# A change to a kernel

A Trainium2 kernel in raw Bass. Each change is traced through the code before it is run; then its result is given, and at the end why.

## The inputs

From the reference program:

~~~python
D_MODEL = 1024
BATCH = 1
SEQ = 2048
DEPTH = 2
N_MIXERS = 2
N_GLA = (DEPTH + 1) // 2
N_POOL = DEPTH // 2
GLA_HEADS = 4
GLA_KD = D_MODEL // 2
GLA_VD = D_MODEL
GLA_DK = GLA_KD // GLA_HEADS
GLA_DV = GLA_VD // GLA_HEADS
GLA_GATE_RANK = 16
GLA_GATE_NORMALIZER = 16.0
GLA_CHUNK = 64
GLA_IN = 2 * GLA_KD + 2 * GLA_VD + GLA_GATE_RANK
POOL_EXPAND = 2
POOL_WIDTH = POOL_EXPAND * D_MODEL
POOL_WINDOWS = (2, 4, 8, 16)
POOL_GROUPS = len(POOL_WINDOWS)
POOL_GW = POOL_WIDTH // POOL_GROUPS
DEEPNORM_ALPHA = (2.0 * DEPTH) ** 0.25
DEEPNORM_BETA = (8.0 * DEPTH) ** -0.25
LN_EPS = 1e-5
RMS_EPS = 1e-6
kernel_name = "gla_pool_interleaved_deepnorm"
_drawn_inputs = setup_inputs
def setup_inputs(seed: int = 0) -> dict:
    key = jax.random.key(seed)
    ks = jax.random.split(key, 16)
    f32 = jnp.float32
    nrm = lambda k, s, sc: (jax.random.normal(k, s, f32) * sc)
    return {
        "x": jax.random.normal(ks[0], (BATCH, SEQ, D_MODEL), f32),
        "gla_w_in": nrm(ks[1], (N_GLA, D_MODEL, GLA_IN), D_MODEL ** -0.5),
        "gla_w_gk": nrm(ks[2], (N_GLA, GLA_GATE_RANK, GLA_KD), GLA_GATE_RANK ** -0.5),
        "gla_b_gk": nrm(ks[3], (N_GLA, GLA_KD), 0.02),
        "gla_norm_w": 1.0 + nrm(ks[4], (N_GLA, GLA_DV), 0.02),
        "gla_w_out": nrm(ks[5], (N_GLA, GLA_VD, D_MODEL), GLA_VD ** -0.5 * DEEPNORM_BETA),
        "pool_w_in": nrm(ks[6], (N_POOL, D_MODEL, 2 * POOL_WIDTH), D_MODEL ** -0.5),
        "pool_w_grp": nrm(ks[7], (N_POOL, POOL_GROUPS, POOL_GW, POOL_GW), POOL_GW ** -0.5),
        "pool_b_grp": nrm(ks[8], (N_POOL, POOL_GROUPS, POOL_GW), 0.02),
        "pool_scale": 1.0 + nrm(ks[9], (N_POOL, POOL_WIDTH), 0.02),
        "pool_w_out": nrm(ks[10], (N_POOL, POOL_WIDTH, D_MODEL), POOL_WIDTH ** -0.5 * DEEPNORM_BETA),
        "ln_g": 1.0 + nrm(ks[11], (DEPTH, D_MODEL), 0.02),
        "ln_b": nrm(ks[12], (DEPTH, D_MODEL), 0.02),
    }
def setup_inputs(seed=0):
    import zlib
    import numpy as np
    out = dict(_drawn_inputs(seed))
    spreads = {}
    factors = {'gla_b_gk': 8.0, 'gla_norm_w': 8.0, 'pool_b_grp': 8.0, 'pool_scale': 8.0}
    for name, (base, spread) in spreads.items():
        noise = np.random.default_rng([zlib.crc32(name.encode()), seed]).standard_normal(out[name].shape)
        drawn = base * np.exp(spread * noise) if base else spread * noise
        out[name] = __import__('jax').numpy.asarray(drawn.astype(out[name].dtype))
    for name, factor in factors.items():
        out[name] = (out[name] * factor).astype(out[name].dtype)
    return out
~~~

## The kernel

This version passes the check below. Parts that the changes do not touch are left out, as marked.

~~~python
import concourse.bass as bass
from concourse import mybir
from contextlib import ExitStack
F32 = mybir.dt.float32
F32R = mybir.dt.float32r
I32 = mybir.dt.int32
ALU = mybir.AluOpType
ACT = mybir.ActivationFunctionType
ds = bass.ds
P = 128
SEQ = 2048
D = 1024
# ... lines 13 to 27 left out
GW = POOL_W // GROUPS
GT = GW // P
# ... lines 30 to 35 left out
PRODUCTS = 7
HALF_K = KT // 2
ORDER = (1, 5, 6, 2, 7, 3, 4)
DMA = 16
class Program:
    ROWS = 2
    QKV_LOADS = 5
    def __init__(self, nc, ctx, a):
        self.nc, self.at, self.a = nc, SBUF_START, a
        sems = lambda name, n: [ctx.enter_context(nc.semaphore(f"{name}{i}")) for i in range(n)]
# ... lines 46 to 75 left out
        self.out_hi_at, self.at = self.at, self.at + KT * D * 4
        self.out_lo_at = self.at
        self.out_raw = self.place("a_w_raw", [P, KT, D])
        self.out_loaded, self.ln_loaded = sems("out_loaded", KT // 2), sems("ln_loaded", 1)[0]
        self.at = self.ln_at
        self.b_hi, self.b_lo, self.b_raw = {}, {}, {}
        for j in ORDER:
# ... lines 83 to 88 left out
        self.qkv0_at = self.at
        self.place_qkv(0)
        self.qkv0_end, self.at = self.at, self.qkv0_at
        self.in_raw0 = self.place("in_raw0", [P, 2 * KT, P])
        self.in_end = self.at
# ... lines 94 to 99 stand in the diff
        self.qkv1_at = self.at = self.head_at + self.qkv0_end - self.qkv0_at
        self.place_qkv(1)
        self.qkv_end = self.at
        self.qkv_loaded = sems("qkv_loaded", 2)
        self.fused_stored, self.g_stored, self.x1_stored = (
            sems(n, 2) for n in ("fused_stored", "g_stored", "x1_stored"))
        self.mixed_stored = sems("mixed_stored", 1)[0]
        self.rows_at = SBUF_END - 4 * D * 4
        self.at = self.rows_at
        self.rows = [self.place(f"rows{s}", [P, D]) for s in range(self.ROWS)]
        self.rows_loaded = sems("rows_loaded", self.ROWS)
        self.at = self.rows_at + 2 * D * 4
        self.stage_a, self.stage_b = (self.place(f"m_stage_{n}", [P, 2, 2, P]) for n in "ab")
        self.stage_t = self.place("m_stage_t", [P, 4, 2, P])
        assert self.at <= SBUF_END
        self.mix_raw_at = self.rows_at - 2 * KT * P * 4
        self.at = self.mix_raw_at
        self.pair_raw0 = self.place("pair_raw0", [P, 2 * KT, P])
        self.pair_loaded = sems("pair_loaded", 2)
    def place(self, name, shape, dtype=F32):
        size = 4
        for n in shape[1:]:
            size *= n
        t = self.nc.alloc_sbuf_tensor_at(name, shape, dtype, offset=self.at)
        self.at += (size + 31) // 32 * 32
        return t
# ... lines 126 to 132 left out
    def load_x_pair(self, sp, raw, i):
        for b in range(2):
            sp.dma_start(raw[:, b * KT:(b + 1) * KT, :].rearrange("p (q k) t -> p q (k t)", q=2),
                         self.x_in[i // HALF_K, 2 * b:2 * b + 2, :, i % HALF_K, :].rearrange("q p n -> p q n")
                         ).then_inc(self.in_loaded[i % 2], DMA)
# ... lines 138 to 163 left out
def prepare(nc, p, a):
    IN, ROWS = 4, 2
# ... lines 166 to 169 left out
    PAIR_AT = 23
    OUT_LAG = 2
    p.at = p.in_end
    w_in = [p.place(f"p_in{s}", [P, GW]) for s in range(IN)]
    assert p.at == p.in_end + 2 * KT * P * 4
    w_grp = p.place("p_grp", [P, GT, GW])
# ... lines 176 to 185 stand in the diff
        def sem(name):
            held.append(nc.alloc_semaphore("p_" + name))
            return held[-1]
        in_loaded = [sem(f"in_loaded{s}") for s in range(IN)]
        rows_loaded = [sem(f"rows_loaded{s}") for s in range(ROWS)]
        stored = p.fused_stored
        grp_loaded = [sem(f"grp_loaded{c}") for c in range(GT)]
        b_loaded = {j: sem(f"b_loaded{j}") for j in V_LOADS}
        (g_hi, g_lo, turned, hi, lo, multiplied, copied, x_turned, x_copied, pool_done, ones_in, w_summed,
         b_summed, b_hi_done) = (
            sem(n) for n in ("g_hi", "g_lo", "turned", "hi", "lo", "multiplied", "copied", "x_turned", "x_copied",
                             "pool_done", "ones_in", "w_summed", "b_summed", "b_hi_done"))
# ... lines 198 to 221 left out
        with nc.Block() as block:
            @block.sync
            def _(sp):
                def load_in(n):
                    if n >= IN:
                        sp.wait_ge(turned, n - IN + 1)
                    sp.dma_start(w_in[n % IN][:], src_in[n % KT, :, n // KT * GW:(n // KT + 1) * GW]
                                 ).then_inc(in_loaded[n % IN], DMA)
# ... lines 230 to 244 left out
                def load_first_pair():
                    for s in range(2):
                        sp.wait_ge(p.x_in_stored[s], DMA)
                    p.load_x_pair(sp, p.in_raw0, 0)
                def load_grp(g):
                    for c in range(GT):
                        if g:
                            sp.wait_ge(g_lo, (g - 1) * GT + c + 1)
                        sp.dma_start(w_grp[:, c, :], src_grp[:, g, c, :]).then_inc(grp_loaded[c], DMA)
                def store(n):
                    sp.wait_ge(copied, n + 1)
                    sp.dma_start(p.w_fused[n // KT * GT:(n // KT + 1) * GT, :, n % KT, :].rearrange("m p c -> p m c"),
# ... lines 257 to 281 left out
            def _(pool):
# ... lines 283 to 307 left out
                r = p.in_raw0
                s1, s2, s3, s4 = p.sums
                a11, a12, a21, a22 = (r[:, q * HALF_K:(q + 1) * HALF_K, :] for q in range(4))
                pool.wait_ge(g_lo, GROUPS * GT)
                pool.wait_ge(p.in_loaded[0], 2 * DMA)
                nc.gpsimd.tensor_tensor(s1[:], a21, a22, ALU.add).then_inc(w_summed, 1)
                nc.gpsimd.tensor_tensor(s3[:], a11, a21, ALU.subtract).then_inc(w_summed, 1)
                pool.wait_ge(w_summed, 1)
                nc.gpsimd.tensor_tensor(s2[:], s1[:], a11, ALU.subtract).then_inc(w_summed, 1)
                pool.wait_ge(w_summed, 3)
                nc.gpsimd.tensor_tensor(s4[:], a12, s2[:], ALU.subtract)
            @block.tensor
            def _(pe):
                def turn(n):
                    pe.wait_ge(in_loaded[n % IN], (n // IN + 1) * DMA)
                    if n >= 2:
                        pe.wait_ge(lo, n - 1)
                    for c in range(GT):
# ... lines 326 to 338 left out
                for n in range(TILES):
# ... lines 340 to 344 left out
                    pe.wait_ge(lo, n + 1)
                    if n >= 2:
                        pe.wait_ge(copied, n - 1)
                    for c in range(GT):
                        if n % KT == 0:
                            pe.wait_ge(g_lo, g * GT + c + 1)
                        last = split_product(nc, out_ps[n % 2], t_hi[n % 2][:, c, :], t_lo[n % 2][:, c, :],
                                             grp_hi[g % 2][:, c, :], grp_lo[g % 2][:, c, :], c == 0, c == GT - 1)
                    last.then_inc(multiplied, 1)
            @block.scalar
            def _(act):
                def copy_out(n):
# ... lines 357 to 359 left out
                    nc.scalar.activation(out[n % 2][:], out_ps[n % 2], ACT.Copy).then_inc(copied, 1)
                def grp_part(g, c):
# ... lines 362 to 364 left out
                    nc.scalar.activation(grp_hi[g % 2][:, c, :], w_grp[:, c, :], ACT.Copy).then_inc(g_hi, 1)
                for n in range(TILES):
# ... lines 367 to 369 left out
                    nc.scalar.activation(t_hi[n % 2][:].rearrange("p c d -> p (c d)"), turned_ps[n % 2],
                                         ACT.Copy).then_inc(hi, 1)
                    if n >= OUT_LAG:
                        copy_out(n - OUT_LAG)
                    if n == 0:
                        for c in range(GT):
                            grp_part(0, c)
                    elif 0 <= n % KT - SPLIT_AT < GT and n // KT + 1 < GROUPS:
                        grp_part(n // KT + 1, n % KT - SPLIT_AT)
                    if x_tile(n) is not None:
                        t = x_tile(n)
                        act.wait_ge(x_turned, t + 1)
                        if t >= 2:
                            act.wait_ge(p.x_in_stored[t % 2], t // 2 * DMA)
                        nc.scalar.activation(x_out[t % 2][:], x_ps[t % 2], ACT.Copy).then_inc(x_copied, 1)
                    if n >= FIRST_PART:
# ... lines 386 to 391 stand in the diff
            def _(dve):
                def grp_part(g, c):
                    dve.wait_ge(g_hi, g * GT + c + 1)
                    nc.vector.tensor_tensor(grp_lo[g % 2][:, c, :], w_grp[:, c, :], grp_hi[g % 2][:, c, :].bitcast(F32),
                                            ALU.subtract).then_inc(g_lo, 1)
                for n in range(TILES):
                    dve.wait_ge(hi, n + 1)
                    nc.vector.tensor_tensor(t_lo[n % 2][:].rearrange("p c d -> p (c d)"), turned_ps[n % 2],
                                            t_hi[n % 2][:].rearrange("p c d -> p (c d)").bitcast(F32),
                                            ALU.subtract).then_inc(lo, 1)
                    if n == 0:
                        for c in range(GT):
                            grp_part(0, c)
                        constants(dve)
                    elif 0 <= n % KT - SPLIT_AT < GT and n // KT + 1 < GROUPS:
                        grp_part(n // KT + 1, n % KT - SPLIT_AT)
                    if n >= FIRST_PART:
                        j, rows = part(n)
# ... lines 410 to 415 stand in the diff
def project(nc, p, a):
    V_STEPS = NT // 2
    EPOCH = V_STEPS
    STEPS = 3 * EPOCH
    UNITS = (("g", 0), ("g", 1), ("qk", 0), ("qk", 1), ("g", 2), ("qk", 2), ("qk", 3), ("g", 3))
    STEP_OF = {unit: r for r, unit in enumerate(UNITS)}
    HALF = SEQ // 2
    HALF_CHUNKS = HALF // CHUNK
    POS = {j: n for n, j in enumerate(ORDER)}
# ... lines 425 to 447 left out
    p.at = p.in_end
    raws = [p.in_raw0, p.place("h_raw1", [P, 2 * KT, P])]
    s1, s2, s3, s4 = p.sums
    p.at = p.head_at
    e_q, e_k, sums = (p.place(f"h_{n}", [P, HALF]) for n in ("e_q", "e_k", "sums"))
    rank = p.place("h_rank", [RANK_ROWS, HALF], F32R)
    alt_at = p.at
# ... lines 455 to 462 stand in the diff
        p.at = at
        w_lo[j] = p.place(f"h_w_lo{j}", [P, HALF_K, P], F32R)
    g_at = p.at
    g_main = p.place("h_g_main", [P, 4, BLK])
    u2 = p.place("h_u2", [P, BLK])
# ... lines 468 to 471 left out
    assert p.at <= SBUF_END
    p.at = p.head_at
    rank_w = p.place("h_rank_w", [P, KT, RANK_ROWS], F32R)
    p.at = p.head_at
    v_out = [p.place(f"h_v_out{s}", [P, 2, D]) for s in range(2)]
    assert p.at == alt_at
    g_alt = p.place("h_g_alt", [P, 4, BLK])
    p.at = alt_at
    terms = p.place("h_terms", [P, 4, BLK])
    p.at = g_at
    rows = p.place("h_rows", [P, D])
    x_out = p.place("h_x_out", [P, KT, P])
    p.at = p.qkv_end
# ... lines 485 to 489 left out
    def sem(name):
        held.append(nc.alloc_semaphore("h_" + name))
        return held[-1]
    pair_loaded, g_stored = p.in_loaded, p.g_stored
    q_stored, k_stored, kn_stored = p.q_stored, p.k_stored, p.kn_stored
# ... lines 495 to 506 stand in the diff
            "silu", "normed"))
    w_src = a["gla_w_in"][0].rearrange("(k p) c -> p k c", p=P)
    N1, N2 = slice(0, BLK), slice(BLK, HALF)
    MAIN, ALT = 0, 1
    def kind(i):
# ... lines 512 to 537 left out
    def weights_ready(i, j):
        if j in (1, 2, 4) or i == 0:
            return pair_loaded[i % 2], 2 * (i // 2 + 1) * DMA
        return w_summed, 4 * (i - 1) + {5: 1, 6: 2, 7: 3, 3: 4}[j]
# ... lines 542 to 561 left out
    with nc.Block() as block:
        @block.sync
        def _(sp):
# ... lines 565 to 571 left out
            def load_x(e, n):
                sp.wait_ge(product_mm, 7 * (e * EPOCH - 1) + n + 1)
                sp.dma_start(x_raw[ORDER[n]][:], p.x_in[e - 1, (0, 1, 3, 7, 4, 5, 6)[ORDER[n] - 1]]
# ... lines 575 to 596 left out
            def store_v(i, b):
                if b:
                    sp.wait_ge(u3_added, i + 1)
                    sp.wait_ge(c21_copied, i + 1)
                else:
                    sp.wait_ge(c11_copied, i + 1)
# ... lines 603 to 626 left out
            def load_columns():
                with nc.allow_non_contiguous_dma(reason="small parameter vectors as columns"):
                    for dst, src in ((p.b_gk, a["gla_b_gk"][0].rearrange("(h d) -> d h", d=P)),
# ... lines 630 to 632 left out
                        sp.dma_start(dst[:], src).then_inc(columns, DMA)
# ... lines 634 to 638 left out
            with nc.allow_non_contiguous_dma(reason="16 columns of the gates' first factor"):
                sp.dma_start(rank_raw[:], w_src[:, :, 2 * KD + 2 * VD:2 * KD + 2 * VD + GATE_RANK]
                             ).then_inc(rank_loaded, DMA)
            for i in range(STEPS):
                e = i // EPOCH + 1
                for n in range(-1, PRODUCTS - 1):
# ... lines 645 to 652 left out
                    if n == 0 and i + 2 < STEPS:
                        sp.wait_ge(w_lo_done, parts_to(i, PRODUCTS - 1))
                        sp.wait_ge(w_hi_done, PRODUCTS * (i + 1))
                        if i:
                            sp.wait_ge(w_summed, 4 * i)
# ... lines 658 to 689 left out
                    if i == STEPS - 1 and n == 0:
                        sp.wait_ge(w_lo_done, parts_to(i, PRODUCTS - 1))
                        sp.wait_ge(w_summed, 4 * i)
# ... lines 693 to 700 left out
                    if i == STEPS - 1 and n >= 1:
                        sp.wait_ge(product_mm, PRODUCTS * i + n + 1)
# ... lines 703 to 707 left out
        def _(pe):
            def free(i, j):
                o = i - 2
                if j == 1 and o >= 0:
                    if kind(o) == "v":
                        pe.wait_ge(c11_copied, o + 1)
# ... lines 714 to 719 left out
                elif j in (6, 2):
                    pe.wait_ge(seeded, i + 1)
                elif j == 7:
                    pe.wait_ge(u2_copied, i + 1)
                elif j == 3:
                    pe.wait_ge(p5_copied, i + 1)
                elif j == 4:
                    pe.wait_ge(u3_added, i + 1)
            def product(i, n):
                j = ORDER[n]
                e = i // EPOCH
                if native(i, n):
                    pe.wait_ge(w_hi_done, PRODUCTS * i + n + 1)
                    pe.wait_ge(x_loaded[n], e * DMA)
                else:
                    pe.wait_ge(w_lo_done, parts_to(i, n))
                    if e and i % EPOCH == 0 or native(i - 1, n):
                        pe.wait_ge(x_lo_done, turns_to(e, n))
                if n == 0 and i < 2:
                    nc.tensor.matmul(bank(i, 6), w_hi[1][:, 0, :], x_hi[1][:, 0, :], start=True, stop=True)
                free(i, j)
                opens = j in (1, 5)
                for k in range(HALF_K):
                    if native(i, n):
                        last = nc.tensor.matmul(shaped(i, bank(i, j)), w_raw[j][:, k, :], moving(i, x_raw[j], k),
                                                start=opens and k == 0, stop=k == HALF_K - 1, skip_group_check=True)
                        continue
                    last = split_product(nc, shaped(i, bank(i, j)), w_hi[j][:, k, :], w_lo[j][:, k, :],
                                         moving(i, x_hi[j], k), moving(i, x_lo[j], k), opens and k == 0, k == HALF_K - 1)
                last.then_inc(product_mm, 1)
            def rank_rows(i):
                half = i // EPOCH - 1
                pe.wait_ge(rank_lo, 3 * (half + 1))
                pe.wait_ge(x_lo_done, turns_to(half + 1, POS[2]))
                if half:
                    pe.wait_ge(kn_copied, 2 * HEADS * half)
                for n, parts in enumerate((((1, 0), (2, HALF_K)), ((1, 0), (5, 0), (3, HALF_K)))):
                    count = 0
                    for j, first in parts:
                        if j in (5, 3):
                            pe.wait_ge(x_lo_done, turns_to(half + 1, POS[j]))
# ... lines 761 to 802 left out
        def _(act):
            def hi_part(i, n):
                if i >= STEPS:
                    return
                act.wait_ge(*weights_ready(i, ORDER[n]))
                if i:
                    act.wait_ge(product_mm, PRODUCTS * (i - 1) + n + 1)
                parts = w_raw if native(i, n) else w_hi
                nc.scalar.activation(parts[ORDER[n]][:], weights(i, ORDER[n]), ACT.Copy).then_inc(w_hi_done, 1)
            def turn_hi(e, n):
                j = ORDER[n]
                act.wait_ge(x_loaded[n], e * DMA)
                act.wait_ge(product_mm, PRODUCTS * (e * EPOCH - 1) + n + 1)
                nc.scalar.activation(x_hi[j][:], x_raw[j][:], ACT.Copy).then_inc(x_hi_done, 1)
# ... lines 817 to 826 left out
            def seed(i):
                o = i - 2
                act.wait_ge(product_mm, PRODUCTS * i + 1)
                if o >= 0:
                    if kind(o) == "v":
                        act.wait_ge(c21_copied, o + 1)
# ... lines 833 to 836 left out
                nc.scalar.activation(bank(i, 6), bank(i, 1), ACT.Copy).then_inc(seeded, 1)
            def copy_u2(i):
                act.wait_ge(product_mm, PRODUCTS * i + POS[6] + 1)
# ... lines 840 to 855 left out
                nc.scalar.activation(dst, bank(i, 6), ACT.Copy).then_inc(u2_copied, 1)
            def copy_p5(i):
                act.wait_ge(product_mm, PRODUCTS * i + POS[5] + 1)
# ... lines 859 to 871 left out
                nc.scalar.activation(dst, bank(i, 5), ACT.Copy).then_inc(p5_copied, 1)
            def copy_c11(i):
                act.wait_ge(product_mm, PRODUCTS * i + POS[2] + 1)
                nc.scalar.activation(v_out[i % 2][:, 0, N1], bank(i, 2), ACT.Copy).then_inc(c11_copied, 1)
            def copy_c21(i):
                act.wait_ge(product_mm, PRODUCTS * i + POS[4] + 1)
                nc.scalar.activation(v_out[i % 2][:, 1, N1], bank(i, 4), ACT.Copy).then_inc(c21_copied, 1)
            def copy_x(u):
# ... lines 880 to 882 left out
                nc.scalar.activation(x_out[:].rearrange("p k t -> p (k t)"), gk_ps, ACT.Copy).then_inc(x_copied, 1)
            def rank_parts(half):
# ... lines 885 to 890 left out
                for r in range(3):
                    nc.scalar.activation(rank_w[:, :, r * PAIR_ROWS:r * PAIR_ROWS + GATE_RANK], rank_raw[:], ACT.Copy
                                         ).then_inc(rank_hi, 1)
            def rank_round(half):
                for n in range(2):
# ... lines 896 to 898 left out
                    nc.scalar.activation(rank[:, n * BLK:(n + 1) * BLK], p.ps[0:RANK_ROWS, 6 + n, :], ACT.Copy
                                         ).then_inc(rank_rounded, 1)
            def gk_part(m):
                act.wait_ge(gk_loaded, (m + 1) * (RANK_ROWS // GATE_RANK) * DMA)
                act.wait_ge(gk_mm, 2 * m)
                nc.scalar.activation(w_gk[:], w_gk_raw[:], ACT.Copy).then_inc(gk_hi, 1)
            def log_abs(m):
# ... lines 906 to 908 left out
                act.wait_ge(columns, 4 * DMA)
# ... lines 910 to 925 left out
            def copy_keys(m):
# ... lines 927 to 929 left out
                for n in range(2):
                    act.wait_ge(turned, 2 * m + n + 1)
                    nc.scalar.activation(kn_of(m)[:, n, :], p.ps[:, 6 + n, :], ACT.Copy).then_inc(kn_copied, 1)
            def silu_of(m):
                i, g = step_of("g", m), gates(m)
                nc.scalar.preload_act_table_set("silu_and_others")
                act.wait_ge(product_mm, PRODUCTS * (i + 1))
# ... lines 937 to 948 left out
            def last_silu(part):
                i = STEPS - 1
                if part == 0:
                    nc.scalar.preload_act_table_set("silu_and_others")
                    act.wait_ge(product_mm, PRODUCTS * i + POS[2] + 1)
                    nc.scalar.activation(g_main[:, 0, :], bank(i, 1), ACT.Silu).then_inc(silu, 1)
                elif part == 1:
                    act.wait_ge(u3_added, i + 1)
                    nc.scalar.activation(g_main[:, 3, :], g_main[:, 3, :], ACT.Silu)
                else:
                    act.wait_ge(c12_added, i + 1)
# ... lines 960 to 966 stand in the diff
                    if n == -1:
                        if 1 <= i <= V_STEPS:
                            copy_c21(i - 1)
                        if i % EPOCH == 1 and i > V_STEPS:
                            rank_round(i // EPOCH - 1)
                    elif n == 0:
# ... lines 973 to 1010 left out
        def _(pool):
            def sums_read(i, j):
                if native(i - 1, POS[j]):
                    pool.wait_ge(w_hi_done, PRODUCTS * (i - 1) + POS[j] + 1)
                else:
                    pool.wait_ge(w_lo_done, parts_to(i - 1, POS[j]))
            def weight_sums(i):
# ... lines 1018 to 1020 left out
                nc.gpsimd.tensor_tensor(s1[:], a21, a22, ALU.add).then_inc(w_summed, 1)
                pool.wait_ge(w_summed, 4 * (i - 1) + 1)
                sums_read(i, 6)
                nc.gpsimd.tensor_tensor(s2[:], s1[:], a11, ALU.subtract).then_inc(w_summed, 1)
                sums_read(i, 7)
                nc.gpsimd.tensor_tensor(s3[:], a11, a21, ALU.subtract).then_inc(w_summed, 1)
                sums_read(i, 3)
                pool.wait_ge(w_summed, 4 * (i - 1) + 2)
                nc.gpsimd.tensor_tensor(s4[:], a12, s2[:], ALU.subtract).then_inc(w_summed, 1)
# ... lines 1030 to 1032 left out
        def _(dve):
            def lo_part(i, n):
                if i >= STEPS or native(i, n):
                    return
                j = ORDER[n]
                dve.wait_ge(w_hi_done, PRODUCTS * i + n + 1)
                nc.vector.tensor_tensor(w_lo[j][:], weights(i, j), w_hi[j][:].bitcast(F32), ALU.subtract
                                        ).then_inc(w_lo_done, 1)
            def turn_lo(e, n):
                j = ORDER[n]
                dve.wait_ge(x_hi_done, turns_to(e, n))
                if n in NATIVE:
                    dve.wait_ge(product_mm, PRODUCTS * e * EPOCH + n + 1)
                nc.vector.tensor_tensor(x_lo[j][:], x_raw[j][:], x_hi[j][:].bitcast(F32), ALU.subtract
                                        ).then_inc(x_lo_done, 1)
            def add_u3(i):
# ... lines 1049 to 1052 left out
                dve.wait_ge(product_mm, PRODUCTS * i + POS[7] + 1)
                dve.wait_ge(p5_copied, i + 1)
                nc.vector.tensor_tensor(dst, bank(i, 7), dst, ALU.add).then_inc(u3_added, 1)
            def add_c12(i):
# ... lines 1057 to 1060 left out
                dve.wait_ge(product_mm, PRODUCTS * i + POS[3] + 1)
                dve.wait_ge(u2_copied, i + 1)
# ... lines 1063 to 1095 left out
            def log_min(m):
# ... lines 1097 to 1099 left out
                dve.wait_ge(columns, 4 * DMA)
# ... lines 1101 to 1120 left out
            def queries(m):
                i = step_of("qk", m)
                dve.wait_ge(q_exp, m + 1)
                for n, src in enumerate((bank(i, 1), u2[:])):
                    if n == 0:
                        dve.wait_ge(product_mm, PRODUCTS * i + POS[2] + 1)
# ... lines 1127 to 1133 left out
            def keys_of(m, n):
# ... lines 1135 to 1139 left out
                if m == LAST:
                    dve.wait_ge(product_mm, PRODUCTS * (STEPS - 1) + 1)
                if n:
                    dve.wait_ge(u3_added, i + 1)
                else:
                    dve.wait_ge(product_mm, PRODUCTS * (i + 1))
# ... lines 1146 to 1155 left out
                nc.vector.tensor_tensor(ends[:, :, :, 0, :], k2[:, :, :, 0, :],
                                        second.to_broadcast([P, 1, HALF_K, CHUNK]), ALU.mult).then_inc(k_done[n], 1)
            def norm_of(m):
                g = gates(m)
                dve.wait_ge(silu, 3 * m + 3)
                dve.wait_ge(columns, 4 * DMA)
# ... lines 1162 to 1168 stand in the diff
            for i in range(STEPS):
                for n in range(-1, PRODUCTS - 1):
                    if n == -1:
                        if i % EPOCH == 1 and i > V_STEPS:
                            rank_round(i // EPOCH - 1)
                    elif n == 4:
# ... lines 1175 to 1207 left out
def attend_and_norm(nc, p, a, phase):
    ln_g, ln_b, raw, ln_loaded = p.ln_g, p.ln_b, p.out_raw, p.ln_loaded
    p.at = p.out_hi_at
    w_hi = p.place("a_w_hi", [P, KT, D], F32R)
    assert p.at == p.out_lo_at
    w_lo = p.place("a_w_lo", [P, KT, D], F32R)
    q, k, k2, kn, v, in_loaded = p.q, p.k, p.k2, p.kn, p.v, p.qkv_loaded
# ... lines 1215 to 1218 left out
    kn_hi, kn_lo = ([p.place(f"a_kn_{n}{s}", [P, KD], F32R) for s in range(2)] for n in ("hi", "lo"))
# ... lines 1220 to 1223 left out
    p.at = square_at
    sum_hi, sum_lo = p.place("a_sum_hi", [P, KD], F32R), p.place("a_sum_lo", [P, KD], F32R)
    p.at = sum_at
    rms = p.place("a_rms", [P, HEADS, P])
    gated = p.place("a_gated", [P, VD])
    assert p.at == p.qkv0_at
    p.at = p.qkv0_end
# ... lines 1231 to 1234 left out
    assert p.at == p.qkv1_at
    p.at = p.qkv_end
# ... lines 1237 to 1244 left out
    p.at = p.mix_raw_at
    v_hi0, v_lo0, v_hi1, v_lo1 = (p.place(f"a_v_{n}", [P, VD], F32R) for n in ("hi0", "lo0", "hi1", "lo1"))
    v_hi, v_lo = [v_hi0, v_hi1], [v_lo0, v_lo1]
    p.at = p.out_end
    stage_rows = [p.place("a_stage_rows0", [P, 2, 2 * P])]
    assert p.at <= p.mix_raw_at
    p.at = p.keep_at
    stage_rows.append(p.place("a_stage_rows1", [P, 2, 2 * P]))
    stage_a, stage_b, stage_t = p.stage_a, p.stage_b, p.stage_t
    sem = lambda name: phase.enter_context(nc.semaphore("a_" + name))
# ... lines 1255 to 1261 left out
    (w_hi_done, w_lo_done, zeroed, scored, masked, kv_mm, states, o_mm, squared, summed, rms_mid, rms_done, o_read,
     gated_done, o_hi_done, o_lo_done, y_mm, y_read, stats_done, moments_done, rstd_done, shifted, normed,
     out_done, kv_hi_done, kv_lo_done, sum_hi_done, sum_lo_done) = (
        sem(n) for n in (
            "w_hi_done", "w_lo_done", "zeroed", "scored", "masked", "kv_mm", "states", "o_mm", "squared", "summed",
# ... lines 1267 to 1298 left out
    def sync(sp, load_first, load_second):
# ... lines 1300 to 1323 left out
        def step(t, s, lag, pair, c=None):
# ... lines 1325 to 1333 left out
            if static and t == NT:
                sp.wait_ge(o_mm, NT)
                sp.wait_ge(kv_mm, NT - 1)
                p.load_pair(sp, p.pair_raw0, GT, 0)
# ... lines 1338 to 1368 left out
    def tensor(pe):
# ... lines 1370 to 1376 left out
        def y_half(t, s, half, lag, c):
# ... lines 1378 to 1381 left out
            for kt in range(KT):
                if isinstance(t, int) and t == LAG:
                    pe.wait_ge(w_lo_done, half * KT + kt + 1)
                if half == 0 and kt == KT // 4 and has(t, lag, 1):
                    mean(t, c)
                last = split_product(nc, y_ps[half], o_hi[s][:, kt, :], o_lo[s][:, kt, :],
                                     w_hi[:, kt, half * BLK:(half + 1) * BLK],
                                     w_lo[:, kt, half * BLK:(half + 1) * BLK], kt == 0, kt == KT - 1)
            last.then_inc(y_mm, 1)
        def y_last(s):
            pe.wait_ge(o_lo_done, NT)
            for part in range(4):
                for half in range(2):
                    if part == 0:
                        pe.wait_ge(y_read, (NT - 1) * 2 - 1 + half)
                    for kt in range(part * 2, part * 2 + 2):
                        last = split_product(nc, y_ps[half], o_hi[s][:, kt, :], o_lo[s][:, kt, :],
                                             w_hi[:, kt, half * BLK:(half + 1) * BLK],
                                             w_lo[:, kt, half * BLK:(half + 1) * BLK], kt == 0, kt == KT - 1)
# ... lines 1401 to 1441 left out
        def step(t, s, lag, pair, c=None):
# ... lines 1443 to 1446 left out
            if attends:
                pe.wait_ge(in_loaded[s], (pair + 1) * (p.QKV_LOADS * DMA))
# ... lines 1449 to 1479 left out
    def scalar(act):
        def kv_parts(t, s, pair, lag):
            act.wait_ge(in_loaded[s], (pair + 1) * (p.QKV_LOADS * DMA))
            if lag >= 2:
                act.wait_ge(kv_mm, t - 1)
            nc.scalar.activation(kn_hi[s][:], kn[s][:], ACT.Copy).then_inc(kv_hi_done, 1)
            nc.scalar.activation(v_hi[s][:], v[s][:], ACT.Copy).then_inc(kv_hi_done, 1)
        def w_parts(t, parts):
            if isinstance(t, int) and t in parts:
                for n in range(*parts[t]):
                    kt, cols = n % KT, slice(n // KT * BLK, (n // KT + 1) * BLK)
                    act.wait_ge(p.out_loaded[kt // 2], DMA)
                    nc.scalar.activation(w_hi[:, kt, cols], raw[:, kt, cols], ACT.Copy).then_inc(w_hi_done, 1)
# ... lines 1493 to 1507 left out
        def copy_stage(c, r):
# ... lines 1509 to 1514 left out
            nc.scalar.activation(stage[:].rearrange("p h k t -> p (h k t)"), sum_ps, ACT.Copy).then_inc(st_copied, 1)
        kv_parts(0, 0, 0, 0)
        nc.scalar.preload_act_table_set("natural_log_exp_and_others")
        def sum_part(t):
            act.wait_ge(summed_squares, t)
            nc.scalar.activation(sum_hi[:], square_sum[:], ACT.Copy).then_inc(sum_hi_done, 1)
        def step(t, s, lag, pair, c=None):
# ... lines 1522 to 1527 left out
            if has(t, lag, 1):
# ... lines 1529 to 1538 left out
                nc.scalar.activation(o_hi[1 - s][:].rearrange("p k c -> p (k c)"), gated[:], ACT.Copy
# ... lines 1540 to 1585 left out
    def vector(dve):
# ... lines 1587 to 1627 left out
        def kv_parts(t, s):
            if isinstance(t, int) and t == 1:
                dve.wait_ge(p.g_stored[0], 6 * 4 * DMA)
            for i, (raw_rows, hi, lo) in enumerate(((kn, kn_hi, kn_lo), (v, v_hi, v_lo))):
# ... lines 1632 to 1637 left out
        def w_parts(t, parts):
            if isinstance(t, int) and t in parts:
                for n in range(*parts[t]):
                    kt, cols = n % KT, slice(n // KT * BLK, (n // KT + 1) * BLK)
                    dve.wait_ge(w_hi_done, n + 1)
                    nc.vector.tensor_tensor(w_lo[:, kt, cols], raw[:, kt, cols], w_hi[:, kt, cols].bitcast(F32),
                                            ALU.subtract).then_inc(w_lo_done, 1)
# ... lines 1645 to 1715 left out
def pool_mix_and_out(nc, p, a, out_dram, phase):
# ... lines 1717 to 1732 left out
    x_hi, x_lo, x_raw, w_hi, w_lo = {}, {}, {}, {}, {}
# ... lines 1734 to 1736 left out
        at = p.at
        x_lo[j] = p.place(f"m_x_lo{j}", [P, HALF_K, BLK], F32R)
        p.at = at
        x_raw[j] = p.place(f"m_x_raw{j}", [P, HALF_K, BLK])
    def place_w(j):
        w_hi[j], w_lo[j] = (p.place(f"m_w_{n}{j}", [P, HALF_K, P], F32R) for n in ("hi", "lo"))
    p.at = p.mix_at
# ... lines 1744 to 1749 left out
    p.at = p.out_hi_at
# ... lines 1751 to 1759 left out
    p.at = p.scores_at
# ... lines 1761 to 1764 left out
    p.at = p.kn_at
# ... lines 1766 to 1770 left out
    p.at = p.qkv0_end
# ... lines 1772 to 1781 left out
    p.at = shared_at
    first_raw = p.place("m_first_raw", [P, HALF_K, BLK])
    p.at = shared_at
    res = [p.place(f"m_res{s}", [P, 2, D]) for s in range(3)]
    assert p.at <= p.mix_raw_at
    p.at = p.rows_at
# ... lines 1788 to 1790 left out
    p.at = p.rows_at
    out_rows = p.place("m_out_rows", [P, 2, D])
    out_terms = p.place("m_out_terms", [P, 4, BLK])
    p.at = p.rows_at
    ahead = [p.place(f"m_ahead{n}", [P, HALF_K, BLK]) for n in range(PRELOADED)]
    p.at = p.rows_at
    ln_g, ln_b = p.place("m_ln_g", [P, D]), p.place("m_ln_b", [P, D])
    sem = lambda name: phase.enter_context(nc.semaphore("m_" + name))
# ... lines 1799 to 1869 left out
    def load_first(sp, n):
        sp.dma_start((ahead[0], ahead[1], first_raw)[n][:], p.x_terms[0, ORDER[n] - 1]).then_inc(x_loaded[n], DMA)
    def load_second(sp):
        p.load_pair(sp, raw[1], TILES[1], 1)
    def sync(sp, y_begun, y_ended, store_last):
# ... lines 1875 to 1899 left out
        def load_stage_rows(t):
            if t:
                sp.wait_ge(stage_turned, 2 * t)
            else:
                for n in range(PRELOADED):
                    sp.wait_ge(x_lo_done, turns_to(0, n))
# ... lines 1906 to 1917 left out
        def load_out_rows(c):
            if c:
                sp.wait_ge(out_summed, 4 * c)
            else:
                for n in range(PRELOADED):
                    sp.wait_ge(x_lo_done, turns_to(1, n))
# ... lines 1924 to 1939 left out
        def load_res(i):
            s = res_at(i)
            if i == MIX:
                sp.wait_ge(x_lo_done, turns_to(2, 0))
# ... lines 1944 to 1969 left out
        for i in range(STEPS):
            s, o, c = set_of(i), i - 1, i - FIRST_CHUNK
            if i and follows(o):
                sp.wait_ge(product_mm, 7 * o + PRODUCTS)
                load_x(epoch(i), PRODUCTS - 1)
            if i != MT and s + 2 < SETS:
                for n in (0, 3, 6):
                    sp.wait_ge(w_lo_done, parts_to(s, n))
                sp.wait_ge(w_summed, 4 * s + 4)
# ... lines 1979 to 1997 left out
            if i in (FIRST_OUT_CHUNK + OUT_CHUNKS + 2, MIX + 2):
                e = epoch(i) + 1
                for n in range(PRELOADED):
                    sp.wait_ge(x_lo_done, turns_to(e - 1, n))
# ... lines 2002 to 2004 left out
            if i == SECOND:
                for n in range(PRELOADED):
                    sp.wait_ge(x_lo_done, turns_to(3, n))
# ... lines 2008 to 2015 left out
            if follows(i):
                for n in range(PRELOADED, 5):
                    sp.wait_ge(product_mm, 7 * i + n + 1)
# ... lines 2019 to 2023 left out
            if follows(i):
                sp.wait_ge(product_mm, 7 * i + 6)
# ... lines 2026 to 2033 left out
    def tensor(pe, banks_read, y_banks_read):
# ... lines 2035 to 2048 left out
        def free(i, j):
            o = i - 2
            if j == 1 and o >= 0:
                pe.wait_ge(*((c11_copied, o + 1) if o < MIX else added(o, 3)))
            elif j == 5 and o >= 0:
                pe.wait_ge(*((c12_added, o + 1) if o < MIX else added(o, 5)))
            elif j in (6, 2):
                pe.wait_ge(seeded, i + 1)
            elif j == 7:
                pe.wait_ge(*((u2_copied, i + 1) if i < MIX else added(i, 2)))
            elif j == 3:
                pe.wait_ge(*((p5_copied, i + 1) if i < MIX else added(i, 1)))
            elif j == 4:
                pe.wait_ge(*((u3_added, i + 1) if i < MIX else added(i, 4)))
        def operands(i, n):
# ... lines 2064 to 2068 left out
            pe.wait_ge(w_lo_done, parts_to(s, n))
            if follows(i - 1) or follows(i - 2):
                pe.wait_ge(x_lo_done, turns_to(e, n))
        def product(i, n):
# ... lines 2073 to 2085 left out
            last.then_inc(product_mm, 1)
# ... lines 2087 to 2094 left out
    def scalar(act, y_ended, last_rstd, last_scale, ended):
        def hi_part(s, n):
            if not parted(s, n):
                return
            act.wait_ge(*weights_ready(s, ORDER[n]))
            if s:
                act.wait_ge(product_mm, 7 * (first_step(s) - 1) + n + 1)
            nc.scalar.activation(w_hi[ORDER[n]][:], weights(s, ORDER[n]), ACT.Copy).then_inc(w_hi_done, 1)
# ... lines 2103 to 2105 left out
        def turn_hi(e, n):
            j = ORDER[n]
            act.wait_ge(x_loaded[n], (e + 1) * DMA)
            if e:
                act.wait_ge(product_mm, 7 * LAST_OF_EPOCH[e] + n + 1)
            nc.scalar.activation(x_hi[j][:], loaded(e, n), ACT.Copy).then_inc(x_hi_done, 1)
# ... lines 2112 to 2132 left out
        for i in range(STEPS):
            o, mixes = i - 1, i < MIX
            if 0 <= o < MIX:
                act.wait_ge(product_mm, 7 * o + PRODUCTS)
# ... lines 2137 to 2145 left out
            act.wait_ge(product_mm, 7 * i + 1)
# ... lines 2147 to 2150 left out
            nc.scalar.activation(bank(i, 6), bank(i, 1), ACT.Copy).then_inc(seeded, 1)
# ... lines 2152 to 2157 left out
            if mixes:
                act.wait_ge(product_mm, 7 * i + POS[5] + 1)
                if i >= 2:
                    act.wait_ge(mixed, i - 1)
                elif i == 0:
                    act.wait_ge(x_lo_done, turns_to(0, 2))
                nc.scalar.activation(z[i % 2][:, N2], bank(i, 5), ACT.Copy).then_inc(p5_copied, 1)
# ... lines 2165 to 2167 left out
            if mixes:
                act.wait_ge(product_mm, 7 * i + POS[6] + 1)
# ... lines 2170 to 2172 left out
                nc.scalar.activation(u2[:], bank(i, 6), ACT.Identity, scale=p.scale[:, m:m + 1]).then_inc(u2_copied, 1)
# ... lines 2174 to 2202 left out
            if mixes:
                act.wait_ge(product_mm, 7 * i + POS[2] + 1)
# ... lines 2205 to 2209 left out
                nc.scalar.activation(h_in[:, PAD:PAD + BLK], bank(i, 2), ACT.Identity, scale=p.scale[:, m:m + 1]
                                     ).then_inc(c11_copied, 1)
        for b in range(2):
            norm_rstd(STEPS - 1, b)
    def gpsimd(pool):
        def sums_read(s, j):
            if s:
                if parted(s - 1, POS[j]):
                    pool.wait_ge(w_lo_done, parts_to(s - 1, POS[j]))
                if native(first_step(s) - 1, POS[j]):
                    pool.wait_ge(product_mm, 7 * (first_step(s) - 1) + POS[j] + 1)
        def weight_sums(s):
# ... lines 2222 to 2224 left out
            nc.gpsimd.tensor_tensor(s1[:], a21, a22, ALU.add).then_inc(w_summed, 1)
            pool.wait_ge(w_summed, 4 * s + 1)
            sums_read(s, 6)
            nc.gpsimd.tensor_tensor(s2[:], s1[:], a11, ALU.subtract).then_inc(w_summed, 1)
            sums_read(s, 7)
            nc.gpsimd.tensor_tensor(s3[:], a11, a21, ALU.subtract).then_inc(w_summed, 1)
            sums_read(s, 3)
            pool.wait_ge(w_summed, 4 * s + 2)
            nc.gpsimd.tensor_tensor(s4[:], a12, s2[:], ALU.subtract).then_inc(w_summed, 1)
# ... lines 2234 to 2265 left out
    def vector(dve, before_last_end, last_residual, last_shift, last_end):
        def lo_part(s, n):
# ... lines 2268 to 2270 left out
            dve.wait_ge(w_hi_done, parts_to(s, n))
            nc.vector.tensor_tensor(w_lo[j][:], weights(s, j), w_hi[j][:].bitcast(F32), ALU.subtract
                                    ).then_inc(w_lo_done, 1)
# ... lines 2274 to 2276 left out
        def turn_lo(e, n):
            j = ORDER[n]
            dve.wait_ge(x_hi_done, turns_to(e, n))
            if n in NATIVE:
                dve.wait_ge(product_mm, 7 * (LAST_OF_EPOCH[e] + 1) + n + 1)
            nc.vector.tensor_tensor(x_lo[j][:], loaded(e, n), x_hi[j][:].bitcast(F32),
                                    ALU.subtract).then_inc(x_lo_done, 1)
# ... lines 2284 to 2510 left out
~~~

## The check

Each version is built for the chip and then run in the instruction-level simulator with its race detector on. The run must end, and the outputs must be finite and agree with the reference within bounds. A version can fail by a data race, a semaphore race, a deadlock, NaN or inf, wrong values, a read of memory that it has not written, or a refusal by the build. The simulator fills memory that was never written with NaN and refuses most reads of bytes that still belong to an earlier tile.

## Change 1, to the kernel above

~~~diff
--- before.py
+++ after.py
@@ -94,6 +94,7 @@
         self.at = self.in_end + 2 * KT * P * 4
         self.sums = [self.place(f"h_s{n}", [P, HALF_K, P]) for n in range(1, 5)]
         self.in_loaded = sems("in_loaded", 2)
+        self.w_hi_done, self.w_lo_done = (sems(n, 1)[0] for n in ("in_hi_done", "in_lo_done"))
         self.x_in_stored = sems("x_in_stored", 2)
         self.q_stored, self.k_stored, self.kn_stored = (sems(n, 1)[0] for n in ("q_stored", "k_stored", "kn_stored"))
         self.head_at = self.in_end + 2 * KT * P * 4 + 4 * HALF_K * P * 4
@@ -176,10 +177,15 @@
     out = [p.place(f"p_out{s}", [P, GW]) for s in range(2)]
     x_out = [p.place(f"p_x{s}", [P, KT, P]) for s in range(2)]
     rows = [p.place(f"p_rows{s}", [P, D]) for s in range(ROWS)]
+    t_hi = [p.place(f"p_t_hi{s}", [P, GT, P], F32R) for s in range(2)]
+    t_lo = [p.place("p_t_lo0", [P, GT, P], F32R)]
+    assert p.at <= p.qkv_end
+    p.at = p.qkv_end
+    first_hi, first_lo = (p.place(f"h_w_{n}1", [P, HALF_K, P], F32R) for n in ("hi", "lo"))
+    p.first_hi, p.first_lo, p.first_end = first_hi, first_lo, p.at
     grp_hi = [p.place(f"p_grp_hi{s}", [P, GT, GW], F32R) for s in range(2)]
     grp_lo = [p.place(f"p_grp_lo{s}", [P, GT, GW], F32R) for s in range(2)]
-    t_hi = [p.place(f"p_t_hi{s}", [P, GT, P], F32R) for s in range(2)]
-    t_lo = [p.place(f"p_t_lo{s}", [P, GT, P], F32R) for s in range(2)]
+    t_lo.append(p.place("p_t_lo1", [P, GT, P], F32R))
     assert p.at <= SBUF_END
     with ExitStack():
         held = []
@@ -386,6 +392,8 @@
                         j, rows = part(n)
                         act.wait_ge(b_summed, V_PARTS[j])
                         nc.scalar.activation(p.b_hi[j][:, rows, :], p.b_raw[j][:, rows, :], ACT.Copy).then_inc(b_hi_done, 1)
+                act.wait_ge(p.in_loaded[0], 2 * DMA)
+                nc.scalar.activation(first_hi[:], p.in_raw0[:, 0:HALF_K, :], ACT.Copy).then_inc(p.w_hi_done, 1)
                 for n in range(TILES - OUT_LAG, TILES):
                     copy_out(n)
             @block.vector
@@ -410,6 +418,9 @@
                         dve.wait_ge(b_hi_done, n - FIRST_PART + 1)
                         nc.vector.tensor_tensor(p.b_lo[j][:, rows, :], p.b_raw[j][:, rows, :],
                                                 p.b_hi[j][:, rows, :].bitcast(F32), ALU.subtract)
+                dve.wait_ge(p.w_hi_done, 1)
+                nc.vector.tensor_tensor(first_lo[:], p.in_raw0[:, 0:HALF_K, :], first_hi[:].bitcast(F32), ALU.subtract
+                                        ).then_inc(p.w_lo_done, 1)
         for s in held:
             nc.gpsimd.sem_clear(s)
             nc.release_semaphore(s)
@@ -455,8 +466,9 @@
     k2_out, kn_out = (p.place(f"h_{n}_out", [P, 2, BLK]) for n in ("k2", "kn"))
     c22 = p.place("h_c22", [P, BLK])
     assert p.at == p.qkv_end
-    w_hi, w_lo, w_raw = {}, {}, {}
-    for j in ORDER:
+    w_hi, w_lo, w_raw = {ORDER[0]: p.first_hi}, {ORDER[0]: p.first_lo}, {}
+    p.at = p.first_end
+    for j in ORDER[1:]:
         w_hi[j] = p.place(f"h_w_hi{j}", [P, HALF_K, P], F32R)
         at = p.at
         w_raw[j] = p.place(f"h_w_raw{j}", [P, HALF_K, P])
@@ -495,12 +507,13 @@
     x_loaded = [sem(f"x_loaded{n}") for n in range(PRODUCTS)]
     v_stored = [sem(f"v_stored{s}") for s in range(2)]
     k_mid, k_done = ([sem(f"{name}{n}") for n in range(2)] for name in ("k_mid", "k_done"))
-    (columns, w_summed, w_hi_done, w_lo_done, x_hi_done, x_lo_done, product_mm, seeded, p5_copied, u2_copied, c11_copied, c21_copied,
+    w_hi_done, w_lo_done = p.w_hi_done, p.w_lo_done
+    (columns, w_summed, x_hi_done, x_lo_done, product_mm, seeded, p5_copied, u2_copied, c11_copied, c21_copied,
      u3_added, c12_added, rows_loaded, x_turned, x_copied, x_stored, x_summed, terms_stored, rank_loaded, rank_hi, rank_lo, rank_mm,
      rank_rounded, rank_ready, gk_loaded, gk_hi, gk_lo, gk_mm, ln_done, chain, scanned, sums_ready, q_exp, exps_ready, ends_ready, q_done,
      turned, kn_copied, silu, normed) = (
         sem(n) for n in (
-            "columns", "w_summed", "w_hi_done", "w_lo_done", "x_hi_done", "x_lo_done", "product_mm", "seeded", "p5_copied",
+            "columns", "w_summed", "x_hi_done", "x_lo_done", "product_mm", "seeded", "p5_copied",
             "u2_copied", "c11_copied", "c21_copied", "u3_added", "c12_added", "rows_loaded", "x_turned", "x_copied", "x_stored", "x_summed", "terms_stored",
             "rank_loaded", "rank_hi", "rank_lo", "rank_mm", "rank_rounded", "rank_ready", "gk_loaded", "gk_hi", "gk_lo",
             "gk_mm", "ln_done", "chain", "scanned", "sums_ready", "q_exp", "exps_ready", "ends_ready", "q_done", "turned", "kn_copied",
@@ -960,7 +973,7 @@
                     nc.scalar.activation(g_main[:, 1, :], g_main[:, 1, :], ACT.Silu).then_inc(silu, 1)
                     act.wait_ge(product_mm, PRODUCTS * STEPS)
                     nc.scalar.activation(g_main[:, 2, :], bank(i, 4), ACT.Silu).then_inc(silu, 1)
-            for n in range(PRODUCTS):
+            for n in range(1, PRODUCTS):
                 hi_part(0, n)
             for i in range(STEPS):
                 for n in range(-1, PRODUCTS - 1):
@@ -1162,7 +1175,7 @@
                 for j in range(2):
                     nc.vector.tensor_scalar(g[:, 2 * j:2 * j + 2, :], g[:, 2 * j:2 * j + 2, :], p.norm_w[:, j:j + 1], None,
                                             ALU.mult).then_inc(normed, 1)
-            for n in range(PRODUCTS):
+            for n in range(1, PRODUCTS):
                 lo_part(0, n)
             x_terms(0, 0)
             x_terms(0, 1)
~~~

### Trace

1. The hunks, in order.
 - `Program`: two persistent semaphores, `self.w_hi_done` and `self.w_lo_done`.
 - `prepare` placement: `t_hi` (2 slots) and `t_lo` slot 0 move below `p.qkv_end`. `first_hi` and `first_lo` go at `p.qkv_end`, followed by `grp_hi`, `grp_lo` and `t_lo` slot 1.
 - `prepare`, ScalarE: one Copy of `p.in_raw0[:, 0:HALF_K, :]` into `first_hi`, before the last two `copy_out` calls.
 - `prepare`, VectorE: one subtract into `first_lo`.
 - `project` placement: entry 1 of `w_hi` and `w_lo` comes from `p`. The loop covers `ORDER[1:]`, so `w_raw` has no entry 1.
 - `project` semaphores: the two names now refer to the ones on `p`.
 - `project`, ScalarE and VectorE: the prologues start at n = 1.

2. Do the moved buffers fit below `p.qkv_end`? GW = 512 and GT = 4. `w_in` is 4 * 2048 = 8192 bytes and `w_grp` is 8192, so `out` starts at `head_at`. `out` takes 4096, `x_out` 8192 and `rows` 8192, reaching head + 20480. `t_hi` takes 4096 and `t_lo0` 2048, reaching head + 26624. In `project`, `e_q`, `e_k`, `sums` take 12288, `rank` 4096, `k2_out` and `kn_out` 8192 and `c22` 2048, which is head + 26624, and `assert p.at == p.qkv_end` fixes that value. The new assert holds with equality, and `t_lo0` ends exactly where `first_hi` begins.

3. Does the upper part fit? `first_hi` and `first_lo` take 4096, the four `grp` tiles 32768 and `t_lo1` 2048. The end is head + 26624 + 38912 = head + 65536, which is 4096 more than before. In `project`, seven pairs of 4096 from head + 26624 reach head + 55296, `g_main` reaches 63488 and `u2` reaches 65536. Those were already placed in the passing version, so `prepare` now reaches the same byte, and `assert p.at <= SBUF_END` holds.

4. Are the addresses the same in both phases? `project` formerly put `w_hi[1]` at `qkv_end` and `w_lo[1]` 2048 above, since `w_raw` rewinds. Now `first_hi` and `first_lo` occupy those bytes and `p.at = p.first_end` resumes at `qkv_end` + 4096. Every later tile keeps its address. The names `h_w_hi1` and `h_w_lo1` are created once each, as the loop skips 1.

5. Is anything in `prepare` writing over `first_hi` or `first_lo`? `grp_hi` begins at `first_end`, and `out`, `x_out`, `rows`, `t_hi` and `t_lo0` lie below. `b_hi`, `b_lo` and `b_raw` are placed before `qkv0_at`. No printed tile of `prepare` overlaps them.

6. Is the source right and loaded? The ScalarE copy follows `act.wait_ge(p.in_loaded[0], 2 * DMA)`. `load_x_pair` issues two DMAs, each `.then_inc(self.in_loaded[i % 2], DMA)`, so 32 needs both complete increments, which the Trainium skill's DMA page requires before data counts as landed. The slice is quarter q = 0, named `a11` by the Pool code. Product 1 must be a11 times b11: the sums are s1, s2, s3 and s4 for 5, 6, 7 and 3, `weights_ready` sends 1 to the raw pair, and `x_in` index 0 serves j = 1. GpSimd only reads `in_raw0`, so there is no write against the new reads.

7. Is the VectorE instruction ordered? It follows `dve.wait_ge(p.w_hi_done, 1)`, which ScalarE raises on completion of `first_hi`. Both inputs are SBUF tiles on 128 partitions, starting in the same quadrant, so the hang of the vector page has no ground. Shapes are [P, 4, 128] throughout, F32R output with the `bitcast(F32)` input as in `lo_part`.

8. Can the ScalarE wait deadlock? It stands after the TILES loop and before `copy_out(30)` and `copy_out(31)` (TILES = 4 * 8 = 32). By then `copy_out(29)` has been issued, so `copied` reaches 30. PE at n = 31 waits `copied` >= 30 and is free. The SP queue must issue `load_first_pair` before it blocks in `store(30)`, which waits `copied` >= 31. The call is left out, but `PAIR_AT = 23` names a trip well before 30. `load_first_pair` itself waits for the first `x_in_stored` increments, whose tiles are copied inside the ScalarE loop. No cycle shows. VectorE waits only on ScalarE there, and ScalarE needs nothing from the new VectorE instruction.

9. Do semaphore values agree? `prepare` leaves both at 1. The clearing loop touches only `held`, and neither new semaphore is in it. `hi_part(0, n)` for n = 1 to 6 brings `w_hi_done` to 7, the number `lo_part(0, 6)` expects. `lo_part(0, 1)` waits for 2, met only after ScalarE's second increment. The middle trip `hi_part(1, 0)` raises it to 8, and `lo_part(1, 0)` waits PRODUCTS + 0 + 1 = 8. The last, i = 23 and n = 6 (EPOCH 8), waits 7 * 23 + 7 = 168. `w_lo_done` counts the non-native parts through `parts_to`, and the first of them was merely made earlier. One engine raises each semaphore, on compute instructions alone, so different increments cannot meet a wait.

10. Who orders reuse of the first part? PE reads `w_hi[1]` and `w_lo[1]` in `product(0, 0)` after `pe.wait_ge(w_lo_done, parts_to(i, n))`, and that increment follows both writes. The warm-up matmul into `bank(i, 6)` comes after that same wait. `hi_part(1, 0)` overwrites after `product_mm` >= 1, and `lo_part(1, 0)` after `w_hi_done` >= 8, which follows it. The pair reload behind `i + 2` waits `w_lo_done` to `parts_to(0, 6)` and `w_hi_done` >= 7. Both include the early instructions that read `in_raw0`.

11. Is `w_raw[1]` read anywhere? `parts = w_raw if native(i, n) else w_hi` picks the container and then indexes it, as does the native matmul. A native product at n = 0 would raise a KeyError while the kernel is built. `NATIVE` and `native` are left out. `rank_rows` gives a hint. It waits `turns_to(half + 1, POS[2])` once for j = 1 and 2, and separately for j = 5 and 3. POS[5] = 1 is below POS[2] = 3, so the separate wait is useful only if product position 1 is turned late, as native positions are through `if n in NATIVE`. Position 0 has no separate wait, which suggests it is turned in the first group and is not native. This is inference, not proof.

12. DMA stores still in flight at the end of `prepare` read `out`, whose address is unchanged, as are those of `x_out` and `rows`. The moved tiles are touched only by engines of that block. The two semaphores now stay allocated in later phases; the total cannot be formed from the printed lines.

13. Weighing. No race, count error or overlap is found. The residual risks are a build error should position 0 be native, and the omitted place of `load_first_pair`. The riskiest new access is ScalarE's read of `in_raw0` in `prepare`, closed by `act.wait_ge(p.in_loaded[0], 2 * DMA)`. The forecast is that the version passes.

Verdict before the run: it passes the check (chance of passing: 84 in 100).

### Result

The version passed the check.

## Why change 1 passed

A near version read memory that it had not written, or went out of bounds:

~~~text
RuntimeError: Attempt to read data for sbuf tensor h_w_hi1_1590 (id: 94) accessed memory that's potentially conflicting with
  - p_first_hi_122 (line 124, 
~~~

From that version to this one:

~~~diff
--- before.py
+++ after.py
@@ -182,5 +182,6 @@
     assert p.at <= p.qkv_end
     p.at = p.qkv_end
-    first_hi, first_lo = (p.place(f"p_first_{n}", [P, HALF_K, P], F32R) for n in ("hi", "lo"))
+    first_hi, first_lo = (p.place(f"h_w_{n}1", [P, HALF_K, P], F32R) for n in ("hi", "lo"))
+    p.first_hi, p.first_lo, p.first_end = first_hi, first_lo, p.at
     grp_hi = [p.place(f"p_grp_hi{s}", [P, GT, GW], F32R) for s in range(2)]
     grp_lo = [p.place(f"p_grp_lo{s}", [P, GT, GW], F32R) for s in range(2)]
@@ -466,6 +467,7 @@
     c22 = p.place("h_c22", [P, BLK])
     assert p.at == p.qkv_end
-    w_hi, w_lo, w_raw = {}, {}, {}
-    for j in ORDER:
+    w_hi, w_lo, w_raw = {ORDER[0]: p.first_hi}, {ORDER[0]: p.first_lo}, {}
+    p.at = p.first_end
+    for j in ORDER[1:]:
         w_hi[j] = p.place(f"h_w_hi{j}", [P, HALF_K, P], F32R)
         at = p.at
~~~

The change moves product 1's first split into `prepare`, but PE reads it in `project`. The weak point is which tile owns those bytes.

`prepare` now places `first_hi` and `first_lo` as `h_w_{n}1` and keeps them in `p.first_hi, p.first_lo, p.first_end`. `project` starts from `{ORDER[0]: p.first_hi}` and `{ORDER[0]: p.first_lo}`, sets `p.at = p.first_end` and loops over `ORDER[1:]`. Writer and reader therefore use one tile object, and every later tile keeps its address.

The near version wrote through tiles named `p_first_hi` and `p_first_lo`, then let `for j in ORDER:` place a second tile at the same `p.qkv_end`. The address was equal, yet the message reports a read of `h_w_hi1_1590` in memory potentially conflicting with `p_first_hi_122`. The rule comes from the check text and this message: the simulator refuses most reads, through another tile, of bytes that still belong to an earlier tile.

The data is ordered too. ScalarE waits `p.in_loaded[0]` at `2 * DMA`, VectorE waits `p.w_hi_done` at 1, and both semaphores stay out of `held`, so their counts carry into `project`.

On a chip. No chip run of this version is shown, and a pass in the simulator leaves that open.

The trace in hindsight. The forecast was right. Step 4 is decisive: it saw that the names "are created once each, as the loop skips 1" and that the addresses match. It did not say that the shared tile object is what makes the read legal, and step 13 named the `in_raw0` read as the riskiest instead. 

Step 5 relied on tile placements partly left out. Step 8 rested on the omitted call of `load_first_pair`, step 11 on a guess about `native`, and step 12 could not form the semaphore total. The run settles these doubts for this version: it builds, so no missing `w_raw` entry is indexed and the semaphores suffice, and it ends without deadlock.

To carry over. When a change makes one phase write a buffer that a later phase reads, check that the later phase uses the same tile object, since this simulator refuses most reads through a second tile at the same address while the bytes still belong to the tile that wrote them. Placing the second tile is not itself refused. Check also that the semaphores' counts survive the boundary.
